# A change to a kernel

A Trainium2 kernel in raw Bass. Each change is traced through the code before it is run; then its result is given, and at the end why.

## The inputs

From the reference program:

~~~python
D_MODEL = 1024
BATCH = 1
SEQ = 1024
DEPTH = 2
DEC_BATCH = 8
DEC_SEQ = 8
PAST_LEN = 2048
PAGE_SIZE = 128
N_A = DEPTH // 2
N_B = DEPTH - N_A
D_RNN = D_MODEL
N_LRU_BLOCKS = 4
LRU_BW = D_RNN // N_LRU_BLOCKS
CONV_W = 4
C_GATE = 8.0
N_HEADS = 16
N_KV_HEADS = 4
HEAD_DIM = 64
GROUP = N_HEADS // N_KV_HEADS
WINDOW = 128
ATTN_BLOCK = WINDOW
N_BUCKETS = 32
MAX_DISTANCE = 128
D_FF = 3 * D_MODEL
FFN_CONV_W = 3
EPS = 1e-6
NEG_INF = -1e30
kernel_name = "yoco_rglru_swa_sink_convffn_step"
~~~

The reference program's inputs, by name, type and shape:

~~~text
x_prompt: float32 [1, 1024, 1024]
x_sample: float32 [8, 8, 1024]
state_lru_h: float32 [1, 8, 1024]
state_lru_conv: float32 [1, 8, 3, 1024]
state_ffn_conv: float32 [2, 8, 2, 3072]
cache_k_win: float32 [8, 128, 4, 64]
cache_v_win: float32 [8, 128, 4, 64]
a_norm: float32 [1, 1024]
a_w_in: float32 [1, 1024, 2048]
a_conv_w: float32 [1, 4, 1024]
a_conv_b: float32 [1, 1024]
a_gate_r_w: float32 [1, 4, 256, 256]
a_gate_r_b: float32 [1, 1024]
a_gate_i_w: float32 [1, 4, 256, 256]
a_gate_i_b: float32 [1, 1024]
a_lambda: float32 [1, 1024]
a_w_out: float32 [1, 1024, 1024]
kv_norm: float32 [1024]
w_kv: float32 [1024, 512]
b_kv: float32 [512]
k_norm: float32 [64]
b_norm: float32 [1, 1024]
w_q: float32 [1, 1024, 1024]
b_q: float32 [1, 1024]
q_norm: float32 [1, 64]
sinks: float32 [1, 16]
w_o: float32 [1, 1024, 1024]
b_o: float32 [1, 1024]
rel_bias: float32 [32, 16]
f_norm: float32 [2, 1024]
f_w_up: float32 [2, 1024, 6144]
f_conv_w: float32 [2, 3, 3072]
f_conv_b: float32 [2, 3072]
f_w_down: float32 [2, 3072, 1024]
~~~

## The kernel

This version passes the check below. Parts that the changes do not touch are left out, as marked.

~~~python
from contextlib import ExitStack
import numpy as np
import concourse.bass as bass
from concourse import mybir
P = 128
F32 = mybir.dt.float32
F32R = mybir.dt.float32r
ACT = mybir.ActivationFunctionType
ALU = mybir.AluOpType
AX_X = mybir.AxisListType.X
ds = bass.ds
D = 1024
SEQ = 1024
DEC_B = 8
DEC_T = 8
NS = DEC_B * DEC_T
T = SEQ + NS
KD = D // P
# ... lines 19 to 25 left out
HD = 64
WIN = 128
NB = SEQ // WIN
# ... lines 29 to 46 left out
(C_ANORM, C_CONVW, C_CONVB, C_RB, C_IB, C_LAM, C_KVN, C_BN, C_FN, C_BO, C_BQ, C_BKV, C_SCONV, C_SH) = \
# ... lines 48 to 54 left out
class Tally:
    def __init__(self, eng, sem):
        self.eng, self.sem, self.at = eng, sem, 0
    def mark(self, ins):
        ins.then_inc(self.sem, 1)
        self.at = self.at + 1
    def settle(self):
        self.eng.wait_ge(self.sem, self.at)
# ... lines 63 to 65 left out
def build(nc, A):
    with ExitStack() as ctx:
# ... lines 68 to 87 left out
        convin = take("convin", [P, 1120], F32)
        y = take("y", [P, T], F32)
        rstd = take("rstd", [P, T], F32)
# ... lines 91 to 100 left out
        qkn = take("qkn", [P, 2], F32)
# ... lines 102 to 114 left out
        qz = at("qz", [P, KD, T], F32, reg_h)
# ... lines 116 to 145 left out
        tr_act = sem("tr_act")
        tr_dve = sem("tr_dve")
        dve_seq = sem("dve_seq")
# ... lines 149 to 152 left out
        stat_sqrt = sem("stat_sqrt")
        xn_mult = sem("xn_mult")
        xn_hi = sem("xn_hi")
        xn_lo = sem("xn_lo")
# ... lines 157 to 194 left out
        hmean = sem("hmean")
        hroot = sem("hroot")
        hnorm = sem("hnorm")
        prep_tr = sem("prep_tr")
        prep_cp = sem("prep_cp")
        qs_ready = sem("qs_ready")
# ... lines 201 to 212 left out
        strip_in_sb = at("strip_in_sb", [BUCKETS + 1, FV + HEADS], F32, reg_h + (KD + 2) * T * 4)
        ksq = at("ksq", [P, T], F32, reg_h + (KD + 2) * T * 4 + 4 * 960)
        strip_sb2 = at("strip_sb2", [HEADS, FV], F32, reg_h + (KD + 2) * T * 4 + 4 * (FV + HEADS))
        def chunk(c):
            return ds(CHUNKS[c][0], CHUNKS[c][1])
        def bank(b, c):
            return ps[:, b, 0:CHUNKS[c][1]]
        def sp_view(buf, hist):
            w = SEQ + hist
            return buf[:, 0:w], buf[:, w:w + DEC_B * (DEC_T + hist)].rearrange("p (b t) -> p b t", b=DEC_B)
        def gate_tiles(c, m):
# ... lines 224 to 227 left out
            return tuple(z[:, ds(2 * c + 2 + i, 1), :].rearrange("p o t -> p (o t)") for i in range(2))
        def requests(ap):
            return ap.rearrange("p (b t) -> p b t", b=DEC_B)
        def w_cols(w, col):
            return w.rearrange("(k p) n -> p k n", p=P)[:, :, ds(col, P)]
        setup = [("x", tt, half) for tt in range(3) for half in range(2)]
        setup += [("x", tt, half) for tt in range(3, 6) for half in range(2)]
# ... lines 235 to 242 stand in the diff
            return 0 if v == 0 else 24 * v - 24 + sum(SQ_ACT)
        def job_out(job, bank_no):
            if job[0] == "p":
                h = job[1]
                return (ps[:, bank_no, 0:4 * NPROW].rearrange("p (k c) -> p k c", k=4), pcol[:, 4 * h:4 * h + 4, 0:NPROW])
# ... lines 248 to 257 left out
        n_set_act, n_set_dve = (NSET + 1) // 2, NSET // 2
        for g in range(3):
            m = 6 * (g + 1)
            TR_ACT_END.append(n_set_act + (m + 1) // 2)
            TR_DVE_END.append(n_set_dve + m // 2)
# ... lines 263 to 266 left out
        steps = [(a, e, b) for a in range(2) for e in range(2) for b in range(NB + 1)]
        NSTEP = len(steps)
# ... lines 269 to 304 left out
        def _(eng):
            def token_rows(tt):
                if tt < 8:
                    src, dst = A["x_prompt"][0, tt * P:(tt + 1) * P, :], xrows[:, tt, :]
                else:
                    src, dst = A["x_sample"].rearrange("b t d -> (b t) d"), xrows[0:NS, 8, :]
                eng.dma_start(dst, src).then_inc(rows_in[tt], 16)
            def parameter_rows():
# ... lines 313 to 321 left out
                for e in range(2):
                    for a in range(2):
                        dst = prow[14:15, a * 512:a * 512 + 512].rearrange("o (j e d) -> o j e d", j=4, e=2)[:, :, e, :]
                        eng.dma_start(dst, bq[:, a, e, :, :]).then_inc(prm_in, 16)
# ... lines 326 to 401 left out
            for t in range(KD):
                a, j, n, s = t // 4, t % 4, N_Q + t // 2, t % 2
                eng.wait_ge(lo_ready[s], n)
                for e in range(2):
                    dst = raw[s][:, :].rearrange("p (k e d) -> p k e d", k=KD, e=2)[:, :, e, :]
                    eng.dma_start(dst, wq[:, :, a, e, j, :]).then_inc(raw_ready[s], 16)
            def attention_data():
# ... lines 409 to 435 left out
                eng.dma_start(A["v_win_p"][0].rearrange("w h d -> w (h d)"), vt[:, NB - 1, :]).then_inc(win_out, 16)
            wo = A["w_o"][0].rearrange("(a e j d) n -> d a e j n", a=2, e=2, j=4)
            for t in range(KD):
# ... lines 439 to 442 left out
                for e in range(2):
                    for a in range(2):
                        dst = raw[s][HD * e:HD * e + HD, a * 512:a * 512 + 512].rearrange("p (j n) -> p j n", j=4)
                        eng.dma_start(dst, wo[:, a, e, :, t * P:(t + 1) * P]).then_inc(raw_ready[s], 16)
            ffn(1, N_F1)
            for g in range(3):
                eng.wait_ge(tr_dve, TR_DVE_END[g])
                eng.wait_ge(tr_act, TR_ACT_END[g])
                if g < 2:
                    dst = A["y_prompt"][0, 384 * g:384 * g + 384, :].rearrange("(i p) d -> p i d", p=P)
                    eng.dma_start(dst, yrows[:, 3 * g:3 * g + 3, :]).then_inc(y_out, 16)
                else:
                    dst = A["y_prompt"][0, 768:1024, :].rearrange("(i p) d -> p i d", p=P)
                    eng.dma_start(dst, yrows[:, 6:8, :]).then_inc(y_out, 16)
# ... lines 457 to 469 left out
        def _(pe):
            pe.wait_ge(const_ready, 4)
            def set_up(first, end):
                for m in range(first, end):
                    job, bk = setup[m], SET_BANK[m]
                    before_m = [i for i in range(m) if SET_BANK[i] == bk]
                    if before_m:
                        pe.wait_ge(tr_act if before_m[-1] % 2 == 0 else tr_dve, before_m[-1] // 2 + 1)
                    if job[0] == "p":
                        pe.wait_ge(prm_in, 16 * N_PRM)
                        for i in range(4):
                            k = 4 * job[1] + i
                            last = pe.transpose(ps[:, bk, i * NPROW:(i + 1) * NPROW], prow[:, k * P:(k + 1) * P],
                                                ident[NS:NS + NPROW, NS:NS + NPROW])
                    elif job[0] == "f":
                        pe.wait_ge(frm_in, 16 * N_FRM)
                        for i in range(12):
                            k = 12 * job[1] + i
                            last = pe.transpose(ps[:, bk, i * NFROW:(i + 1) * NFROW], frow[:, k * P:(k + 1) * P],
                                                ident[0:NFROW, 0:NFROW])
                    else:
                        _, tt, h = job
                        w = P if tt < 8 else NS
                        pe.wait_ge(rows_in[tt], 16)
                        for i in range(4):
                            k = 4 * h + i
                            last = pe.transpose(ps[:, bk, i * w:(i + 1) * w], xrows[0:w, tt, k * P:(k + 1) * P],
                                                ident[0:w, 0:w])
                    last.then_inc(tr_ready, 1)
# ... lines 499 to 517 left out
            def stats(v, c):
                if v == 0:
                    pe.wait_ge(sq_added, sum(SQ_ACT[:c + 1]))
# ... lines 521 to 523 left out
                if c == 2:
                    pe.wait_ge(stat_sqrt, 3 * v + 1)
                out = bank(6 + c % 2, c)
                last = pe.matmul(out, ones[:, :], t2[:, chunk(c)], start=True, stop=(v > 0))
                if v == 0:
                    last = pe.matmul(out, ones[:, :], convin[:, ds(384, CHUNKS[c][1])], start=False, stop=True)
                last.then_inc(stat_ready, 1)
            def first_pair(n, u, v, slots=None):
# ... lines 532 to 539 left out
                for c in range(3):
                    for s in range(2):
                        if c == 0:
                            pe.wait_ge(hi_ready[s], n + 1)
                            pe.wait_ge(lo_ready[s], n + 1)
                        piece(n, s, c, KD, nhi, nlo,
                              None if s else first_piece if v == 0 and c < 2 else normed(u))
                        if (c, s) == (0, 1) and v:
# ... lines 548 to 564 stand in the diff
                if first:
                    first_pair(0, 0, 0)
                else:
                    for s in range(2):
                        unit(4 * c, s, KD, nhi, nlo)
# ... lines 570 to 582 left out
            for ks in (range(KD - 2), range(KD - 2, KD)):
                for s in range(2):
                    if ks[0] == 0:
                        pe.wait_ge(hi_ready[s], N_OUT + 1)
                        pe.wait_ge(lo_ready[s], N_OUT + 1)
                    for c in range(3):
                        if ks[0] == 0:
                            pe.wait_ge(bank_free[3 * s + c], N_OUT)
                        for k in ks:
# ... lines 592 to 595 left out
                            w, out = ds(k * P, P), bank(3 * s + c, c)
# ... lines 597 to 641 left out
            def head_stat(i, c):
                pe.wait_ge(hsq, i + 1)
                if 3 * i + c >= 2:
                    pe.wait_ge(hroot, 3 * i + c - 1)
                src = ksq if i == 1 else y
                pe.matmul(bank(6 + (3 * i + c) % 2, c), blockones[:, :], src[:, chunk(c)], start=True, stop=True)\
                  .then_inc(hmean, 1)
# ... lines 649 to 651 left out
            def kv_slots(q):
                if q == 3:
                    pe.wait_ge(strip_in, 32)
                    pe.wait_ge(strip_one, 1)
                    pe.wait_ge(stat_sqrt, 8)
# ... lines 657 to 659 left out
            pe.wait_ge(stat_sqrt, 9)
# ... lines 661 to 663 left out
            for c in range(3):
                for s in range(2):
# ... lines 666 to 677 left out
                    else:
                        if q == 3:
                            pe.wait_ge(hroot, 6)
# ... lines 681 to 702 left out
            for m in range(3, 6):
                pe.wait_ge(bank_free[m], N_O)
                if m == 4:
                    pe.wait_ge(hnorm, 2)
                prep_job(m)
            head_stats(2 + KD - 1)
            pe.wait_ge(ck_in, 16)
            pe.wait_ge(hroot, 3 * (2 + KD))
            for m in range(6, len(jobs)):
                if m >= 8:
                    pe.wait_ge(prep_dve if (m - 8) % 2 else prep_cp, (m - 8) // 2 + 1)
# ... lines 714 to 724 stand in the diff
                    k0 = 0 if b > 0 else WIN
                    for j in range(4):
                        out = ps[:, 2 * (i % 2) + j // 2, (j % 2) * 256 + k0:(j % 2) * 256 + 256]
                        last = pe.matmul(out, qz[h0:h0 + HD, 4 * a + j, b * WIN:(b + 1) * WIN],
                                         kf[h0:h0 + HD, a, (b - 1) * WIN + k0:(b + 1) * WIN], start=True, stop=True)
# ... lines 730 to 736 stand in the diff
                                  start=True, stop=True)
                        last = pe.matmul(ps[o0:o0 + 32, 2 * (i % 2), c0 + WIN:c0 + LS], q, kf[h0:h0 + HD, a, new],
                                         start=True, stop=True)
                last.then_inc(sc_ready, 1)
            def transposes(i):
# ... lines 742 to 745 left out
                if b < NB:
# ... lines 747 to 757 left out
            def values(i):
                a, e, b = steps[i]
                h0, g = HD * e, 2 * a + e
# ... lines 761 to 764 left out
                col = ds(g * HD, HD)
                if b < NB:
                    for h in range(0 if b > 0 else 1, 2):
                        last = pe.matmul(ps[h0:h0 + HD, out, :], vt[:, b - 1 + h, col], pt[:, h, :],
                                         start=(h == 0 or b == 0), stop=(h == 1))
                else:
                    pe.wait_ge(cv_in, 16)
                    pe.wait_ge(vnew_in, 16 * DEC_B)
# ... lines 773 to 788 left out
            pe.wait_ge(sc_read, NSTEP)
            pe.wait_ge(pt_copied, NSTEP)
            pe.wait_ge(o_copied, NSTEP)
# ... lines 792 to 804 left out
            for m, (tt, h) in enumerate(ends):
                if m >= 8:
                    pe.wait_ge(tr_act if m % 2 == 0 else tr_dve,
# ... lines 808 to 814 left out
        def _(act):
            def set_up(first, end):
                for m in range(first, end, 2):
                    act.wait_ge(tr_ready, m + 1)
                    view, dst = job_out(setup[m], SET_BANK[m])
                    act.activation(dst, view, ACT.Copy).then_inc(tr_act, 1)
            def prep(n, s, cols, phase=""):
                act.wait_ge(raw_ready[s], raw_count_at(n, phase))
                wait(act, bank_ready[3 * s + 2], n)
                act.activation(whi[s][:, 0:cols], raw[s][:, 0:cols], ACT.Copy).then_inc(hi_ready[s], 1)
# ... lines 825 to 827 left out
            def square(v, k, c):
                act.wait_ge(sq_added, sq_base(v) + 3 * k + c - 2)
                act.activation(t1[:, chunk(c)], x[:, k, chunk(c)], ACT.Square).then_inc(sq_done, 1)
            def root(v, c):
                act.wait_ge(stat_ready, 3 * v + c + 1)
                act.activation(rstd[:, chunk(c)], bank(6 + c % 2, c), ACT.Sqrt, bias=epst[:, 0:1])\
                   .then_inc(stat_sqrt, 1)
            def norm_hi(u, v, chunks, between=None):
                for c in chunks:
                    w = CHUNKS[c][1]
                    for k in range(KD):
                        act.wait_ge(xn_mult, 24 * u + 8 * c + k + 1)
                        act.activation(nhi[:, k, chunk(c)], y[:, ds((k % 2) * 384, w)], ACT.Copy).then_inc(xn_hi, 1)
                        if between:
# ... lines 842 to 866 stand in the diff
                gp, gs = sp_view(convin, hist)
                wait(act, conv_done, convs)
                wait(act, stash_done, stashes)
                for c in range(3):
# ... lines 871 to 877 left out
            def lru_block(c, last):
                for s in range(2):
                    n, kt = 4 * c, 2 * c + s
                    evac_conv(s, n, 3, 2 * kt, kt)
                    prep(n + 1, s, KD * P)
# ... lines 883 to 886 left out
                for s in range(2):
                    n = 4 * c + 1
                    for ch in range(3):
# ... lines 890 to 892 left out
                        act.activation(z[:, ds(2 * c + s, 1), chunk(ch)], bank(b, ch).rearrange("p (o t) -> p o t", o=1),
                                       ACT.Gelu_apprx_tanh).then_inc(bank_free[b], 1)
                        if ch == 1:
                            prep(n + 1, s, 2 * P)
# ... lines 897 to 901 left out
                for m in range(2):
                    n, kt = 4 * c + 2 + m, 2 * c + m
                    for s, t, col in zip(range(2), gate_tiles(c, m), (C_RB, C_IB)):
                        for ch in range(3):
# ... lines 906 to 908 left out
                            act.activation(t[:, chunk(ch)], bank(b, ch), ACT.Sigmoid,
                                           bias=pcol[:, ds(kt, 1), col]).then_inc(bank_free[b], 1)
                            if ch == 1:
                                prep(n + 1, s, 2 * P if m == 0 else KD * P)
                for m in range(2):
# ... lines 914 to 917 left out
                    act.activation(rstd[:, :], t, ACT.Tanh, scale=sp[:, 0, ds(kt, 1)]).then_inc(tanh_done, 1)
                    apart()
                    act.wait_ge(tanh_done, kt + 1)
                    act.activation(t, t, ACT.Exp, scale=sp[:, 1, ds(kt, 1)]).then_inc(a_ready, 1)
# ... lines 922 to 929 left out
                act.activation(nhi[:, k, :], z[:, k, :], ACT.Copy).then_inc(z_hi, 1)
            def residual(n, i, v, last_cols, phase, last=False, u=None):
                for s in range(2):
                    for c in range(3):
# ... lines 934 to 940 stand in the diff
                        act.activation(t1[:, chunk(c)].rearrange("p (o t) -> p o t", o=1),
                                       x[:, ds(2 * i + s, 1), chunk(c)], ACT.Square).then_inc(sq_done, 1)
                    if not (last and s == 1):
                        prep(n + 1, s, last_cols, phase)
# ... lines 945 to 947 left out
            norm_hi(1, 1, [1, 2])
            def ffn(layer, n0, v, phase):
                def block_(b, last):
                    nb = n0 + b * (FB + KD // 2)
                    def tile(j, next_cols):
# ... lines 953 to 955 left out
                        prep(n + 1, 0, next_cols, phase)
                        act.wait_ge(conv_done, 2 * (KD + f) + 2)
                        act.activation(y[:, :], y[:, :], ACT.Gelu_apprx_tanh).then_inc(gelu_done, 1)
                        for c in range(3):
                            act.wait_ge(bank_free[3 + c], n + 1)
                            apart()
                            act.activation(hhi[:, ds(j, 1), chunk(c)], y[:, chunk(c)].rearrange("p (o t) -> p o t", o=1),
                                           ACT.Copy).then_inc(hhi_done, 1)
                        prep(n + 1, 1, next_cols, phase)
# ... lines 965 to 968 left out
                    if last and layer == 0:
                        with act.Fori(0, KD // 2 - 1) as i:
                            residual(nd + i, i, v, FB * P, phase)
# ... lines 972 to 982 left out
            def state_copy(layer, m):
                _, view, dst = state_jobs(layer)[m]
                act.wait_ge(fst_tr, STATE0[layer] + m + 1)
                act.activation(dst, view, ACT.Copy).then_inc(fst_cp, 1)
            def states_to_dram(layer):
# ... lines 988 to 991 left out
                if layer == 0:
                    for dst, lo, hi in ((A["lru_conv_p"][0, 0], 32, 35),
                                        (A["lru_conv_s"][0].rearrange("b w d -> (b w) d"), 0, 24),
                                        (A["lru_h_p"][0], 35, 36), (A["lru_h_s"][0], 24, 32)):
                        act.dma_start(dst, lout[lo:hi, :]).then_inc(states_out, 16)
            ffn(0, N_F0, 2, "")
            norm_hi(2, 2, [1, 2])
            def head_roots(i):
                for c in range(3):
                    act.wait_ge(hmean, 3 * i + c + 1)
                    if c == 0:
                        act.wait_ge(hnorm, i)
                    act.activation(convin[:, chunk(c)], bank(6 + (3 * i + c) % 2, c), ACT.Sqrt, bias=epst[:, 0:1])\
                       .then_inc(hroot, 1)
            def kv_out(m, s, c):
                b = 3 * s + c
                dst = kf[:, s, chunk(c)] if m == 0 else (t1, t2)[s][:, chunk(c)]
# ... lines 1009 to 1055 left out
            def prep_out(ms):
                for m in ms:
                    if m % 2 == 0:
                        _, view, dst = jobs[m]
                        act.wait_ge(prep_tr, m + 1)
                        act.activation(dst, view, ACT.Copy).then_inc(prep_cp, 1)
            for t in range(KD):
# ... lines 1063 to 1071 left out
                act.wait_ge(hmean, 3 * (2 + t))
                act.activation(y[:, :], qz[:, t, :], ACT.Square).then_inc(hsq, 1)
# ... lines 1074 to 1110 left out
            act.wait_ge(win_out, 16 * (4 + 2 * DEC_B))
            for k in range(KD):
                act.wait_ge(o_copied, NSTEP)
                act.activation(nhi[:, k, :], qz[:, k, :], ACT.Copy).then_inc(z_hi, 1)
# ... lines 1115 to 1117 left out
            norm_hi(4, 3, [1, 2])
# ... lines 1119 to 1122 left out
            for m in range(len(ends)):
                if m % 2 == 0:
                    act.wait_ge(tr_ready, NSET + m + 1)
                    view, dst = end_out(m)
                    act.activation(dst, view, ACT.Copy).then_inc(tr_act, 1)
            act.wait_ge(states_out, 16 * 8)
        @block.vector
        def _(dve):
# ... lines 1131 to 1133 left out
            seq.mark(dve.memset(blockones[:, :], 0.0))
            seq.settle()
            dve.memset(blockones[0:HD, 0:HD], 1.0 / HD)
            dve.memset(blockones[HD:P, HD:P], 1.0 / HD).then_inc(const_ready, 1)
            def set_up(first, end):
                for m in range(first + 1, end, 2):
                    dve.wait_ge(tr_ready, m + 1)
                    view, dst = job_out(setup[m], SET_BANK[m])
                    dve.tensor_copy(dst, view).then_inc(tr_dve, 1)
            def prep(n, s, cols):
                dve.wait_ge(hi_ready[s], n + 1)
                dve.tensor_tensor(wlo[s][:, 0:cols], raw[s][:, 0:cols], whi[s][:, 0:cols].bitcast(F32), ALU.subtract)\
                   .then_inc(lo_ready[s], 1)
            def recip(v, c):
                dve.wait_ge(stat_sqrt, 3 * v + c + 1)
                seq.mark(dve.reciprocal(rstd[:, chunk(c)], rstd[:, chunk(c)]))
            def norm(u, gain, v, chunks, between=None):
                order = [(c, k) for c in chunks for k in range(KD)]
                for j in range(len(order) + 1):
                    i = 8 * order[0][0] + j
                    if j < len(order):
                        c, k = order[j]
                        if k == 0 and v is not None:
                            seq.settle()
                        if i >= 2:
                            dve.wait_ge(xn_lo, 24 * u + i - 1)
                        dve.scalar_tensor_tensor(y[:, ds((k % 2) * 384, CHUNKS[c][1])], x[:, k, chunk(c)],
                                                 pcol[:, k, gain:gain + 1], rstd[:, chunk(c)], ALU.mult, ALU.mult)\
                           .then_inc(xn_mult, 1)
                    if j >= 1:
                        c, k = order[j - 1]
                        dve.wait_ge(xn_mult, 24 * u + i)
                        dve.wait_ge(xn_hi, 24 * u + i)
                        dve.tensor_tensor(nlo[:, k, chunk(c)], y[:, ds((k % 2) * 384, CHUNKS[c][1])],
# ... lines 1168 to 1174 stand in the diff
                dve.wait_ge(tr_dve, SET_END[c] // 2)
                wait(dve, stat_ready, c)
                w = CHUNKS[c][1]
                part, total = convin[:, 0:w], convin[:, 384:384 + w]
                for k in range(SQ_ACT[c], KD):
                    seq.mark(dve.tensor_tensor(part if k > SQ_ACT[c] else total, x[:, k, chunk(c)], x[:, k, chunk(c)], ALU.mult))
                    seq.settle()
                    if k > SQ_ACT[c]:
                        ins = dve.tensor_tensor(total, total, part, ALU.add)
                        if k < KD - 1:
                            seq.mark(ins)
                            seq.settle()
                        else:
                            ins.then_inc(sq_dve, 1)
            set_up(0, SET_END[0])
# ... lines 1190 to 1204 stand in the diff
            seq.mark(dve.tensor_scalar(spt[:, 2, :], lam, -1.0, 0.0, ALU.mult, ALU.max))
            seq.mark(dve.tensor_scalar(spt[:, 3, :], lam, 0.0, None, ALU.max))
            seq.settle()
            dve.tensor_tensor(spt[:, 0, :], spt[:, 2, :], spt[:, 3, :], ALU.add).then_inc(sp_ready, 1)
            dve.wait_ge(sp_exp, 1)
            seq.mark(dve.tensor_scalar(spt[:, 0, :], spt[:, 1, :], 2.0, None, ALU.add))
            seq.settle()
            seq.mark(dve.reciprocal(spt[:, 0, :], spt[:, 0, :]))
            seq.settle()
            seq.mark(dve.tensor_tensor(spt[:, 0, :], spt[:, 0, :], spt[:, 1, :], ALU.mult))
            seq.settle()
            seq.mark(dve.tensor_tensor(spt[:, 1, :], spt[:, 0, :], spt[:, 0, :], ALU.mult))
            seq.settle()
            terms = 9
            seq.mark(dve.tensor_scalar(spt[:, 3, :], spt[:, 1, :], 1.0 / (2 * terms + 1), 1.0 / (2 * terms - 1),
                                       ALU.mult, ALU.add))
            seq.settle()
            for i in range(terms - 2, -1, -1):
                seq.mark(dve.tensor_tensor(spt[:, 3, :], spt[:, 3, :], spt[:, 1, :], ALU.mult))
                seq.settle()
                seq.mark(dve.tensor_scalar(spt[:, 3, :], spt[:, 3, :], 1.0 / (2 * i + 1), None, ALU.add))
                seq.settle()
            seq.mark(dve.tensor_tensor(spt[:, 3, :], spt[:, 3, :], spt[:, 0, :], ALU.mult))
            seq.settle()
            seq.mark(dve.scalar_tensor_tensor(spt[:, 3, :], spt[:, 3, :], 2.0, spt[:, 2, :], ALU.mult, ALU.add))
            seq.settle()
            seq.mark(dve.tensor_scalar(sp[:, 0, :], spt[:, 3, :], C_GATE, None, ALU.mult))
            seq.mark(dve.tensor_scalar(sp[:, 1, :], spt[:, 3, :], -C_GATE, None, ALU.mult))
            seq.settle()
            def conv(taps, hist, w, b, hists, free_banks, n, before):
                gp, gs = sp_view(convin, hist)
# ... lines 1236 to 1240 left out
                for i in range(taps):
                    t = taps - 1 - i
                    for o, g, m in ((yp, gp[:, t:t + SEQ], "p"), (ys, gs[:, :, t:t + DEC_T], "s")):
                        if i == 0:
                            ins = dve.tensor_scalar(o, g, w(t), b, ALU.mult, ALU.add)
                        else:
                            ins = dve.scalar_tensor_tensor(o, g, w(t), o, ALU.mult, ALU.add)
# ... lines 1248 to 1253 left out
            def lru_block(c, last, start):
# ... lines 1255 to 1268 left out
                for m in range(2):
# ... lines 1270 to 1280 left out
                    dve.scalar_tensor_tensor(y[:, :], y[:, :], 1.0, rstd[:, :], ALU.add, ALU.mult).then_inc(one_a2, 1)
                    first1, first2 = (requests(t[:, SEQ:T])[:, :, 0] for t in (ta, tb))
                    h0 = pcol[:, ds(kt, 1), C_SH:C_SH + DEC_B].rearrange("p o b -> p (o b)")
                    seq.mark(dve.tensor_tensor(h0a[:, :], first1, h0, ALU.mult))
                    seq.settle()
                    seq.mark(dve.tensor_scalar(first1, first1, 0.0, None, ALU.mult))
                    dve.wait_ge(root_ready, kt + 1)
                    seq.mark(dve.tensor_tensor(tb, tb, y[:, :], ALU.mult))
                    seq.settle()
                    seq.mark(dve.tensor_tensor(first2, first2, h0a[:, :], ALU.add))
                    seq.settle()
                    dve.tensor_tensor_scan(tb, ta, tb, 0.0, ALU.mult, ALU.add).then_inc(scan_done, 1)
                    if last:
                        dve.wait_ge(scan_done, kt + 1)
                        dve.wait_ge(z_ready, kt)
                        zt = z[:, ds(kt, 1), :].rearrange("p o t -> p (o t)")
                        dve.tensor_tensor(zt, zt, tb, ALU.mult).then_inc(z_ready, 1)
# ... lines 1298 to 1306 left out
                dve.wait_ge(z_hi, k + 1)
                dve.wait_ge(hlast_done, KD)
                dve.tensor_tensor(nlo[:, k, :], z[:, k, :], nhi[:, k, :].bitcast(F32), ALU.subtract).then_inc(z_lo, 1)
            def residual(n, i, next_cols, bias_col=None, last=False, v=None, u=None, gain=None):
                for s in range(2):
# ... lines 1312 to 1318 stand in the diff
                        if bias_col is None:
                            ins = dve.tensor_tensor(xt, bank(b, c), xt, ALU.add)
                        else:
                            ins = dve.scalar_tensor_tensor(xt, bank(b, c), pcol[:, ds(2 * i + s, 1), bias_col], xt,
                                                           ALU.add, ALU.add)
                        ins.then_inc(bank_free[b], 1)
                    if not last and not (v is not None and s == 1):
                        prep(n + 1, s, next_cols)
            with dve.Fori(0, KD // 2 - 1) as i:
                residual(N_OUT + i, i, KD * P)
            residual(N_F0 - 1, KD // 2 - 1, KD * P, v=1, u=1, gain=C_FN)
            norm(1, C_FN, 1, [1, 2])
            FT_MARKS = 2 * (FFN_W - 1)
            def ffn(layer, n0):
                start = seq.at
                def block_(b):
                    nb = n0 + b * (FB + KD // 2)
                    def tile(j, next_cols):
# ... lines 1337 to 1341 left out
                        conv(FFN_W, 2, lambda t: fcol[:, ds(f, 1), col + F_W + t], fcol[:, ds(f, 1), col + F_B],
                             KD + g + 1, (0, 1, 2), n, lambda: prep(n + 1, 0, next_cols))
                        dve.wait_ge(gelu_done, g + 1)
                        for c in range(3):
                            dve.wait_ge(bank_ready[3 + c], n + 1)
                            dve.tensor_tensor(y[:, chunk(c)], bank(3 + c, c), y[:, chunk(c)], ALU.mult)\
                               .then_inc(bank_free[3 + c], 1)
                        for c in range(3):
# ... lines 1350 to 1353 left out
                            dve.tensor_tensor(lt, y[:, chunk(c)], ht, ALU.subtract).then_inc(hlo_done, 1)
# ... lines 1355 to 1368 left out
                residual(nd, KD // 2 - 1, KD * P, last=(layer == 1), v=2 if layer == 0 else None, u=2,
                         gain=C_KVN)
            ffn(0, N_F0)
            dve.memset(strip_in_sb[BUCKETS:BUCKETS + 1, FV:FV + HEADS], 1.0).then_inc(strip_one, 1)
            norm(2, C_KVN, 2, [1, 2])
            def head_norm(i, tile_, gain):
                for c in range(3):
                    dve.wait_ge(hroot, 3 * i + c + 1)
                    seq.mark(dve.reciprocal(convin[:, chunk(c)], convin[:, chunk(c)]))
                seq.settle()
                dve.scalar_tensor_tensor(tile_, tile_, qkn[:, gain:gain + 1], convin[:, 0:T], ALU.mult, ALU.mult)\
                   .then_inc(hnorm, 1)
            for s in range(2):
                prep(N_KV + 1, s, KD * P)
            for s in range(2):
                head_norm(s, kf[:, s, :], 1)
            dve.wait_ge(hmean, 3)
            for c in range(3):
                for s in range(2):
                    dve.wait_ge(bank_ready[3 * s + c], N_Q)
                norm(3, C_BN, None, [c], lambda k: prep(N_Q, 0, KD * P) if (c, k) == (0, 6) else None)
                if c == 0:
                    prep(N_Q, 1, KD * P)
            jobs = prep_jobs()
            for t in range(KD):
                if t == KD - 1:
                    head_norm(2 + t - 1, qz[:, t - 1, :], 0)
                prep(N_Q + t // 2 + 1, t % 2, KD * P)
                if t < KD - 2:
# ... lines 1398 to 1405 stand in the diff
            def before_exp(i):
                a, e, b = steps[i]
                g = 2 * a + e
                st = stat[:, :, 4 * (i % NPB):4 * (i % NPB) + 4]
                dve.wait_ge(sc_ready, i + 1)
                if i >= NPB:
                    dve.wait_ge(pt_ready, i - NPB + 1)
                if i % (NB + 1) == 0:
# ... lines 1414 to 1419 stand in the diff
                    w = pb[i % NPB][:, :, k0:]
                    bs = bias[:, 4 * g:4 * g + 4, k0:]
                    sk = sinkb[:, 4 * g:4 * g + 4]
                    dve.scalar_tensor_tensor(w, sc, SCALE, bs, ALU.mult, ALU.add).then_inc(sc_read, 1)
                else:
                    m = 2
                    w = pb[i % NPB][:, :, :].rearrange("p a b -> p (a b)")[:, 0:2 * LS].rearrange("p (h s) -> p h s", h=2)
                    for h in range(2):
                        ins = dve.scalar_tensor_tensor(w[:, h, :], ps[:, 2 * (i % 2), h * LS:(h + 1) * LS], SCALE,
                                                       sbias[:, g, :], ALU.mult, ALU.add)
                    ins.then_inc(sc_read, 1)
                dve.wait_ge(sc_read, i + 1)
                seq.mark(dve.tensor_reduce(st[:, 0, 0:m], w, AX_X, ALU.max))
                seq.settle()
                if b < NB:
                    seq.mark(dve.tensor_tensor(st[:, 0, 0:m], st[:, 0, 0:m], sk, ALU.max))
                    seq.settle()
                    seq.mark(dve.tensor_tensor(st[:, 4, 0:m], sk, st[:, 0, 0:m], ALU.subtract))
                else:
                    seq.mark(dve.tensor_scalar(st[:, 0, 0:m], st[:, 0, 0:m], sinks_s[:, g:g + 1], None, ALU.max))
                    seq.settle()
                    seq.mark(dve.tensor_scalar(st[:, 4, 0:m], st[:, 0, 0:m], -1.0, sinks_s[:, g:g + 1], ALU.mult,
                                               ALU.add))
                dve.tensor_scalar(st[:, 1, 0:m], st[:, 0, 0:m], -1.0, None, ALU.mult).then_inc(max_ready, 1)
            def after_exp(i):
                a, e, b = steps[i]
                st = stat[:, :, 4 * (i % NPB):4 * (i % NPB) + 4]
                m = 4 if b < NB else 2
                dve.wait_ge(exp_done, i + 1)
                seq.mark(dve.tensor_tensor(st[:, 5, 0:m], st[:, 2, 0:m], st[:, 3, 0:m], ALU.add))
                seq.settle()
                dve.reciprocal(st[:, 6, 0:m], st[:, 5, 0:m]).then_inc(inv_ready, 1)
            def take_out(i):
                a, e, b = steps[i]
                h0 = HD * e
                dve.wait_ge(o_ready, i + 1)
                src = ps[h0:h0 + HD, 6 + i % 2, :]
                if b < NB:
                    dst = qz[h0:h0 + HD, 4 * a:4 * a + 4, b * WIN:(b + 1) * WIN]
                    dve.tensor_copy(dst, src.rearrange("p (j q) -> p j q", j=4)).then_inc(o_copied, 1)
                else:
# ... lines 1461 to 1477 stand in the diff
            for k in range(KD):
                dve.wait_ge(z_hi, KD + k + 1)
                dve.tensor_tensor(nlo[:, k, :], qz[:, k, :], nhi[:, k, :].bitcast(F32), ALU.subtract).then_inc(z_lo, 1)
            with dve.Fori(0, KD // 2 - 1) as i:
                residual(N_O + i, i, KD * P, bias_col=C_BO)
            residual(N_F1 - 1, KD // 2 - 1, KD * P, bias_col=C_BO, v=3, u=4, gain=C_FN + 1)
            norm(4, C_FN + 1, 3, [1, 2])
            ffn(1, N_F1)
            for m in range(len(ends)):
                if m % 2 == 1:
                    dve.wait_ge(tr_ready, NSET + m + 1)
                    view, dst = end_out(m)
                    dve.tensor_copy(dst, view).then_inc(tr_dve, 1)
        @block.gpsimd
        def _(pool):
            seq = Tally(pool, pool_seq)
            seq.mark(pool.memset(ident[:, :], 0.0))
            seq.settle()
            pool.affine_select(out=ident[:, :], in_=ident[:, :], compare_op=ALU.not_equal, fill=1.0, base=0,
                               pattern=[[-1, P]], channel_multiplier=1).then_inc(const_ready, 1)
            def sum_squares(v):
                for c in range(3):
                    seq.mark(pool.memset(t2[:, chunk(c)], 0.0))
                seq.settle()
                with pool.Fori(0, KD) as k:
                    for c in range(3):
                        pool.wait_ge(sq_done, sq_base(v) + 3 * k + c + 1)
                        pool.wait_ge(sq_added, sq_base(v) + 3 * k + c - 2)
                        pool.tensor_tensor(t2[:, chunk(c)], t2[:, chunk(c)], t1[:, chunk(c)], ALU.add)\
                            .then_inc(sq_added, 1)
            for i, (c, k) in enumerate((c, k) for c in range(3) for k in range(SQ_ACT[c])):
                t = t1[:, ds((i % 2) * 384, CHUNKS[c][1])]
                pool.wait_ge(sq_done, i + 1)
                if k == 0:
                    pool.tensor_copy(t2[:, chunk(c)], t).then_inc(sq_added, 1)
                else:
                    pool.wait_ge(sq_added, i)
                    pool.tensor_tensor(t2[:, chunk(c)], t2[:, chunk(c)], t, ALU.add).then_inc(sq_added, 1)
            pool.wait_ge(tr_act, n_set_act)
            pool.wait_ge(tr_dve, n_set_dve)
# ... lines 1518 to 1529 left out
            def lru_block(c, last):
# ... lines 1531 to 1540 left out
                for m in range(2):
# ... lines 1542 to 1544 left out
                    if not last:
                        zt = z[:, ds(kt, 1), :].rearrange("p o t -> p (o t)")
                        pool.tensor_tensor(zt, zt, h, ALU.mult).then_inc(z_ready, 1)
                    pool.tensor_copy(lstash[:, ds(kt, 1), 35:36], h[:, SEQ - 1:SEQ].rearrange("p (o t) -> p o t", o=1))
                    pool.tensor_copy(lstash[:, ds(kt, 1), 24:32].rearrange("p o b -> p (o b)"),
                                     requests(h[:, SEQ:T])[:, :, DEC_T - 1]).then_inc(hlast_done, 1)
# ... lines 1551 to 1572 left out
            for i in range(NSTEP):
# ... lines 1574 to 1581 left out
                pool.tensor_tensor(w, w, inv.broadcast_to([P, m, w.shape[2]]), ALU.mult).then_inc(p_ready, 1)
            pool.wait_ge(z_hi, KD + 1)
            pool.wait_ge(o_copied, NSTEP)
# ... lines 1585 to 1605 left out
def kernel(**inputs):
# ... lines 1607 to 1612 left out
    for name, a in [*inputs.items(), ("onehot", onehot_strip())]:
        a = _np.ascontiguousarray(a)
        arrays[f"in_{name}"] = a
        A[name] = nc.dram_tensor(f"in_{name}", a.shape, _mybir.dt.from_np(a.dtype), kind="ExternalInput").ap()
    for name, shape in _OUTS:
        A[name] = nc.dram_tensor(f"out_{name}", shape, _mybir.dt.float32, kind="ExternalOutput").ap()
# ... lines 1619 to 1621 left out
~~~

## The check

Each version is built for the chip and then run in the instruction-level simulator with its race detector on. The run must end, and the outputs must be finite and agree with the reference within bounds. A version can fail by a data race, a semaphore race, a deadlock, NaN or inf, wrong values, a read of memory that it has not written, or a refusal by the build. The simulator fills memory that was never written with NaN and refuses most reads of bytes that still belong to an earlier tile. The race detector takes semaphore waits and drains, with what follows from them, as order. Queue order serves between TensorE's matmuls and transposes, except in the row-tile case below; on another engine it does not order a compute instruction's write after an earlier compute instruction's read, whatever the distance. It also counts as data races, when nothing orders them, two engines on one PSUM bank and 32-partition quadrant, reads included; two matmuls from different row tiles of one tiling mode into one bank and quadrant; and two Pool instructions in which different Q7 cores both read or both write the same 16 partitions, the cores being counted from each operand's start partition. A wait on an engine's compute instruction covers its earlier compute instructions. Most reads of SBUF or PSUM bytes last written under another tensor's name are refused, padding included.

## Change 1, to the kernel above

~~~diff
--- before.py
+++ after.py
@@ -235,8 +235,8 @@
         setup += [("p", half) for half in range(2)]
         setup += [("x", tt, half) for tt in range(6, 9) for half in range(2)]
         setup += [("f", half) for half in range(2)]
-        SET_BANK = [0, 1, 2, 3, 4, 5] + [0, 1, 2, 3, 4, 5] + [0, 1] + [2, 1, 4, 5, 2, 1] + [4, 5]
-        SET_END = [6, 14, 22]
+        SET_BANK = [0, 1, 2, 3, 4, 5] + [0, 1, 2, 3, 4, 5] + [0, 1] + [2, 1, 4, 5, 2, 1] + [6, 7]
+        SET_END = [6, 14, 20]
         SQ_ACT = [4, 6, 6]
         NSET = len(setup)
         def sq_base(v):
@@ -548,17 +548,22 @@
                             stats(v, 2)
                         if slots:
                             slots(2 * c + s)
-                        if (v, c, s) == (0, 0, 1):
+                        if (v, c, s) == (0, 0, 0):
                             set_up(SET_END[1], SET_END[2])
-                            pe.wait_ge(tr_act, n_set_act)
-                            pe.wait_ge(tr_dve, n_set_dve)
+                        elif (v, c, s) == (0, 0, 1):
+                            pe.wait_ge(tr_act, SET_END[2] // 2)
+                            pe.wait_ge(tr_dve, SET_END[2] // 2)
+                        elif (v, c, s) == (0, 1, 1):
+                            pe.wait_ge(stat_sqrt, 3)
+                            set_up(SET_END[2], NSET)
             def normed(u):
                 def before(c, k):
                     if k % 2 == 0:
                         pe.wait_ge(xn_lo, 24 * u + 8 * c + k + 2)
                 return before
-            set_up(0, SET_END[1])
+            set_up(0, SET_END[1] - 2)
             stats(0, 0)
+            set_up(SET_END[1] - 2, SET_END[1])
             pe.wait_ge(tr_act, SET_END[1] // 2)
             pe.wait_ge(tr_dve, SET_END[1] // 2)
             def lru_block(c, first=False):
@@ -714,11 +719,14 @@
                 prep_job(m)
             pe.wait_ge(prep_cp, len(jobs) // 2)
             pe.wait_ge(prep_dve, len(jobs) // 2)
-            pe.wait_ge(hnorm, 2 + KD)
-            pe.wait_ge(qs_ready, 2)
+            pe.wait_ge(hnorm, 2 + KD // 2)
             def scores(i):
                 a, e, b = steps[i]
                 h0 = HD * e
+                if i == NSTEP // 2:
+                    pe.wait_ge(hnorm, 2 + KD)
+                if b == NB:
+                    pe.wait_ge(qs_ready, a + 1)
                 if i >= 2:
                     pe.wait_ge(sc_read, i - 1)
                 if b < NB:
@@ -730,7 +738,7 @@
                 else:
                     for r in range(DEC_B):
                         new = ds(SEQ + r * DEC_T, DEC_T)
-                        q = convin[h0:h0 + HD, ds(256 * a + 32 * r, 32)]
+                        q = rstd[h0:h0 + HD, ds(256 * a + 32 * r, 32)]
                         o0 = 32 * (r % 4)
                         c0 = LS * (r // 4)
                         pe.matmul(ps[o0:o0 + 32, 2 * (i % 2), c0:c0 + WIN], q, kct[h0:h0 + HD, a, r * WIN:(r + 1) * WIN],
@@ -842,25 +850,32 @@
                             between(k)
                         if k == (3 if v else 5) and c < 2 and v is not None and (v, c) != (0, 0):
                             root(v, c + 1)
-            def squares_in(c):
+            def squares_in(c, ks):
                 act.wait_ge(tr_act, SET_END[c] // 2)
                 act.wait_ge(tr_dve, SET_END[c] // 2)
-                for k in range(SQ_ACT[c]):
+                for k in ks:
                     i = sum(SQ_ACT[:c]) + k
                     wait(act, sq_added, i - 1 if i >= 2 else 0)
                     act.activation(t1[:, ds((i % 2) * 384, CHUNKS[c][1])], x[:, k, chunk(c)], ACT.Square)\
                        .then_inc(sq_done, 1)
             set_up(0, SET_END[0])
-            squares_in(0)
-            set_up(SET_END[0], SET_END[1])
+            squares_in(0, range(SQ_ACT[0]))
+            set_up(SET_END[0], SET_END[1] - 2)
             root(0, 0)
-            squares_in(1)
-            prep(0, 0, KD * P)
-            prep(0, 1, KD * P)
-            norm_hi(0, 0, [0], lambda k: root(0, 1) if k == 6 else None)
+            set_up(SET_END[1] - 2, SET_END[1])
+            def first_chunk_in(k):
+                if k == 0:
+                    prep(0, 0, KD * P)
+                if k < SQ_ACT[1]:
+                    squares_in(1, [k])
+                if k == SQ_ACT[1]:
+                    prep(0, 1, KD * P)
+                    root(0, 1)
+            norm_hi(0, 0, [0], first_chunk_in)
             set_up(SET_END[1], SET_END[2])
-            norm_hi(0, 0, [1], lambda k: squares_in(2) if k == 3 else None)
+            norm_hi(0, 0, [1], lambda k: squares_in(2, range(SQ_ACT[2])) if k == 3 else None)
             norm_hi(0, 0, [2])
+            set_up(SET_END[2], NSET)
             act.wait_ge(sp_ready, 1)
             act.activation(spt[:, 1, :], spt[:, 0, :], ACT.Exp, scale=-1.0).then_inc(sp_exp, 1)
             def evac_conv(s, n, hist, convs, stashes):
@@ -934,7 +949,7 @@
                         if last and s == 1 and c == 1:
                             root(v, 0)
                         if last and s == 1 and c == 2:
-                            norm_hi(u, v, [0], lambda k: prep(n + 1, 1, last_cols, phase) if k == 3 else None)
+                            norm_hi(u, v, [0], lambda k: prep(n + 1, 1, last_cols, phase) if k == 5 else None)
                         act.wait_ge(bank_free[3 * s + c], n + 1)
                         act.wait_ge(sq_added, sq_base(v) + 6 * i + 3 * s + c - 2)
                         apart()
@@ -1168,7 +1183,7 @@
                                           nhi[:, k, chunk(c)].bitcast(F32), ALU.subtract).then_inc(xn_lo, 1)
                         if between:
                             between(k)
-                        if k == 5 and c < 2 and v:
+                        if k == KD - 1 and c < 2 and v:
                             recip(v, c + 1)
             def squares_in(c):
                 dve.wait_ge(tr_act, SET_END[c] // 2)
@@ -1190,15 +1205,22 @@
             squares_in(0)
             set_up(SET_END[0], SET_END[1])
             recip(0, 0)
-            squares_in(1)
-            prep(0, 0, KD * P)
-            prep(0, 1, KD * P)
-            norm(0, C_ANORM, 0, [0])
+            def first_chunk_in(k):
+                if k == 0:
+                    prep(0, 0, KD * P)
+                elif k == 2:
+                    squares_in(1)
+                elif k == KD - 1:
+                    prep(0, 1, KD * P)
+            dve.wait_ge(tr_act, SET_END[1] // 2)
+            dve.wait_ge(tr_dve, SET_END[1] // 2)
+            norm(0, C_ANORM, 0, [0], first_chunk_in)
             recip(0, 1)
             set_up(SET_END[1], SET_END[2])
             norm(0, C_ANORM, 0, [1], lambda k: squares_in(2) if k == 3 else None)
             recip(0, 2)
             norm(0, C_ANORM, 0, [2])
+            set_up(SET_END[2], NSET)
             dve.wait_ge(sq_dve, 3)
             seq.mark(dve.memset(convin[:, 0:CONV_W - 1], 0.0))
             lam = pcol[:, :, C_LAM]
@@ -1312,7 +1334,7 @@
                     for c in range(3):
                         if v is not None and s == 1 and c == 2:
                             recip(v, 0)
-                            norm(u, gain, v, [0], lambda k: prep(n + 1, 1, next_cols) if k == 5 else None)
+                            norm(u, gain, v, [0], lambda k: prep(n + 1, 1, next_cols) if k == KD - 1 else None)
                         b = 3 * s + c
                         dve.wait_ge(bank_ready[b], n + 1)
                         xt = x[:, ds(2 * i + s, 1), chunk(c)].rearrange("p o t -> p (o t)")
@@ -1398,8 +1420,6 @@
                     head_norm(2 + t, qz[:, t, :], 0)
             dve.wait_ge(strip_out, 16)
             for m in range(1, len(jobs), 2):
-                if m == 7:
-                    head_norm(2 + KD - 1, qz[:, KD - 1, :], 0)
                 _, view, dst = jobs[m]
                 dve.wait_ge(prep_tr, m + 1)
                 dve.tensor_copy(dst, view).then_inc(prep_dve, 1)
@@ -1414,6 +1434,8 @@
                     dve.wait_ge(bias_in[g], 16)
                 if i == NB:
                     dve.wait_ge(sbias_in, 16 * 16)
+                if i == 2:
+                    dve.wait_ge(hmean, 3 * (2 + KD))
                 if b < NB:
                     m, k0 = 4, (0 if b > 0 else WIN)
                     sc = ps[:, 2 * (i % 2):2 * (i % 2) + 2, :].rearrange("p a (j s) -> p (a j) s", j=2)[:, :, k0:]
@@ -1461,17 +1483,32 @@
                     dst = qz[h0:h0 + HD, 4 * a:4 * a + 4, SEQ:T].rearrange("p j (r t) -> p j r t", r=DEC_B)
                     dve.tensor_copy(dst, src[:, 0:32 * DEC_B].rearrange("p (r j t) -> p j r t", r=DEC_B, j=4))\
                        .then_inc(o_copied, 1)
-            dve.wait_ge(hnorm, 2 + KD)
-            for a in range(2):
+            def request_queries(a):
                 src = qz[:, 4 * a:4 * a + 4, SEQ:T].rearrange("p j (r t) -> p r j t", r=DEC_B)
-                dst = convin[:, 256 * a:256 * a + 256].rearrange("p (r j t) -> p r j t", r=DEC_B, j=4)
+                dst = rstd[:, 256 * a:256 * a + 256].rearrange("p (r j t) -> p r j t", r=DEC_B, j=4)
                 dve.tensor_copy(dst, src).then_inc(qs_ready, 1)
+            dve.wait_ge(hnorm, 2 + KD // 2)
+            request_queries(0)
             dve.wait_ge(sink_in, 16 * 17)
+            def last_query_tile(i):
+                t = 2 + KD - 1
+                if i < 3:
+                    dve.wait_ge(hroot, 3 * t + i + 1)
+                    seq.mark(dve.reciprocal(convin[:, chunk(i)], convin[:, chunk(i)]))
+                elif i == 3:
+                    seq.settle()
+                    dve.scalar_tensor_tensor(qz[:, KD - 1, :], qz[:, KD - 1, :], qkn[:, 0:1], convin[:, 0:T],
+                                             ALU.mult, ALU.mult).then_inc(hnorm, 1)
+                elif i == 4:
+                    dve.wait_ge(hnorm, 2 + KD)
+                    request_queries(1)
             before_exp(0)
             for i in range(NSTEP):
                 if i + 1 < NSTEP:
                     before_exp(i + 1)
                 after_exp(i)
+                if i >= 1:
+                    last_query_tile(i - 1)
                 if i >= 1:
                     take_out(i - 1)
             take_out(NSTEP - 1)
~~~

### Trace

**Step 1. The hunks, in order.**
- `SET_BANK`/`SET_END`: the two "f" jobs move to banks 6 and 7; the third set-up group ends at 20, not 22.
- PE `first_pair`: `set_up(14, 20)` moves to (0,0,0). Waits of 10 on `tr_act` and `tr_dve` stand at (0,0,1). `set_up(20, 22)` comes at (0,1,1) behind `stat_sqrt` 3. `stats(0, 0)` now runs before jobs 12 and 13.
- PE `scores`: `hnorm` and `qs_ready` waits are split, and the request queries are read from `rstd` instead of `convin`.
- ACT set-up: `squares_in(c, ks)` is interleaved with the chunk 0 norm, together with preps and `root(0, 1)`.
- ACT `residual`: its prep callback moves from k 3 to k 5.
- DVE `norm`: `recip(v, c + 1)` moves from k 5 to k 7 (`KD - 1`).
- DVE set-up: `squares_in(1)` and the preps move into the chunk 0 norm; job 21 comes after chunk 2.
- DVE `residual`: its prep moves from k 5 to k 7.
- DVE attention: the last `head_norm` is split over steps, request queries go to `rstd`, and a `hmean` wait is added.

**Step 2. Do the new set-up banks collide?** Jobs 14..19 use banks 2, 1, 4, 5, 2, 1. When they are issued, piece (0,0) has used bank 0, and piece (0,1) will use bank 3. Job 15 on bank 1 waits for job 13 (`tr_dve` 7), and job 19 waits for job 15 (`tr_dve` 8). Piece (1,0) writes bank 1 only after `pe.wait_ge(tr_dve, SET_END[2] // 2)`, which is 10 and covers job 19. Job 20 on bank 6 and job 21 on bank 7 have an empty `before_m`, but `pe.wait_ge(stat_sqrt, 3)` puts all three roots' reads of banks 6 and 7 ahead of them. The next use of those banks under v = 1 follows `sq_added`, which Pool increments after its own `n_set_act` and `n_set_dve` waits.

**Step 3. Can the interleaved start deadlock?** On ACT, at k = 0, prep(0,0) gives `hi_ready[0]`. DVE prep(0,0) at its own k = 0 gives `lo_ready[0]`, so PE enters piece (0,0). ACT squares for k 0..5 bring `sq_done` to 10, and Pool follows with `sq_added` 10. DVE `squares_in(1)` after k 2 waits `stat_ready` 1, which is already met by `root(0, 0)`'s producer. ACT at k 6 issues prep(0,1), then `root(0, 1)`, which needs `stat_ready` 2.

The place where `first_piece` issues `stats(0, 1)` is left out. The old ACT code also ran that root at k 6, and neither the squares nor the DVE k 2 work needs more from PE. DVE prep(0,1) after k 7 waits for `hi_ready[1]`, which ACT gave at k 6. No cycle appears.

**Step 4. Is `pcol` written before the first norm reads it?** The "p" jobs are 12 (ACT) and 13 (DVE). DVE waits `tr_act` 7 and `tr_dve` 7 before `norm(0, C_ANORM, 0, [0], first_chunk_in)`. That closes it.

**Step 5. The moved reciprocal, v = 0.** `recip(v, c + 1)` inside `norm` is guarded by `and v`, so v = 0 never runs it. The explicit `recip(0, 1)` and `recip(0, 2)` stand between the norm calls, and each next norm settles at k = 0.

**Step 6. The moved reciprocal, v = 1, chunk 0.** `norm(u, gain, v, [0], ...)` has 8 entries, and j runs 0..8. At j = 8 there is no multiply. The low part of (0,7) runs, then the prep, then `recip(1, 1)`. The following `norm(1, C_FN, 1, [1, 2])` starts with (1,0), where k = 0 gives `seq.settle()`. Chunk 1 therefore reads a finished reciprocal.

**Step 7. The moved reciprocal, v = 1, from chunk 1 to chunk 2.** Here `order` has 16 entries: (1,0)..(1,7), (2,0)..(2,7). Each trip first issues the multiply of `order[j]`, then the low part of `order[j - 1]`, then tests k of `order[j - 1]`.
- j = 6, old code: the low part of (1,5), then `recip(1, 2)`. The multiply of (2,0) at j = 8 settled behind it.
- j = 8, new code: `c, k = order[8]` = (2,0). `seq.settle()` waits for earlier marks, but `recip(1, 2)` is not yet among them. The `scalar_tensor_tensor` then reads `rstd[:, chunk(2)]`.
- Still j = 8: `c, k = order[7]` = (1,7). Its low part is issued, and now k == KD - 1 and c = 1, so `recip(1, 2)` reads and overwrites `rstd[:, chunk(2)]`.
- j = 9: the multiply of (2,1) has k = 1, so no settle, and it reads `rstd[:, chunk(2)]`.

**Step 8. Is there any order between the (2,0) multiply and the reciprocal?** With i = 8 + 8 = 16 and u = 1, the low part waits `xn_mult` 24 + 16 = 40. Multiply (1,7) is increment 40 and (2,0) is 41, so its completion is not covered. The `xn_hi` wait of 40 covers (1,7) as well. `recip` itself waits only `stat_sqrt` 3·1 + 2 + 1 = 6, an ACT increment independent of (2,0). The reciprocal's write thus has no order after the earlier read, and queue order on this engine does not supply one.

**Step 9. Is the (2,1) read ordered after the reciprocal?** At j = 9, i = 17, its wait is `xn_lo` 24 + 16 = 40. The low part of (1,7) is increment 40, issued before the reciprocal. The reciprocal increments only `dve_seq`, through `seq.mark`, and no settle comes before (2,1). This is a same-engine read after write with no wait. The Trainium skill's VectorE page says that the DRAIN does not make such a read safe.

**Step 10. Does ACT's root also race the (2,0) read?** ACT runs `root(1, 2)` after the copy of (1,3). DVE at j = 7 has waited `xn_hi` 39, the copy of (1,6), which comes later on ACT. The root is ordered, so (2,0) sees the square root rather than its inverse. Values would also be wrong, but the two unordered accesses sit in the same place.

**Step 11. The remaining hunks.** Moving the preps in `residual` to ACT k 5 and DVE k 7 keeps ACT ahead. In attention, `hnorm` 6 covers query tiles 0..3 for a = 0. `scores(18)` waits `hnorm` 10, which `last_query_tile(3)` gives at loop trip 4. Step 8 waits `qs_ready` 1, and step 26 waits 2. `before_exp(2)` waits `hmean` 30 before `qz` tile 7 is rewritten. No earlier fault is visible here.

**Step 12. Ranking.** The first fault met is in `norm(1, C_FN, 1, [1, 2])`: the (2,0) multiply and `recip(1, 2)` on `rstd` chunk 2, then the (2,1) read. It lies in program order on every schedule, with no wait to close it, and repeats at v = 2 and 3. The race detector should report it before any output comparison sees the wrong scale. The forecast is a data race.

Verdict before the run: it fails with a data race (chance of passing: 4 in 100).

### Result

The version failed with a data race.

~~~text
RaceCondition: Single-core race (core 0)
READ(rstd_62) without proper synchronization with prior op WRITE(rstd_62) which is DVE instruction #359, but this READ is only synchronized with DVE instructions through #358.
Prior Instruction I-10336 : DVE Reciprocal wait:S[stat_sqrt]>=6 out=[dt.float32@rstd_62_set+768:[[1088, 128], [1, 320]]] in=[dt.float32@rstd_62_set+768:[[1088, 128], [1, 320]]]  update:S[dve_seq]++1
Current Instruction I-10338 : DVE TensorScalarPtr wait:S[xn_lo]>=40 out=[dt.float32@y_61_set+384:[[1088, 128], [1, 320]]] in=[dt.float32@x_49_set+1856:[[8704, 128], [1, 320]], dt.float32@pcol_65_set+63:[[416, 128], [1, 1]], dt.float32@rstd_62_set+768:[[1088, 128], [1, 320]]] op0=AluOpType.mult reverse0=False op1=AluOpType.mult reverse1=False apply_transpose=False is_tensor_scalar_addr=False is_scalar_tensor_tensor=True is_tensor_tensor_scan=False negate_second_output=False  update:S[xn_mult]++1
~~~

## Trying a fix

Steps 7 and 9 found it: I-10336 is `recip(1, 2)` (`stat_sqrt` 6), and I-10338 is the (2,1) multiply, placed by `y` offset 384 and `xn_lo` 40. The repair marks that reciprocal before the (2,0) multiply's `seq.settle()`; `KD - 2` is the latest value of the `k` test that does so.

~~~diff
--- before.py
+++ after.py
@@ -1184,5 +1184,5 @@
                         if between:
                             between(k)
-                        if k == KD - 1 and c < 2 and v:
+                        if k == KD - 2 and c < 2 and v:
                             recip(v, c + 1)
             def squares_in(c):
~~~

At j = 7 the low part of (1,6) precedes `recip(1, 2)`; at j = 8 the settle covers that mark before (2,0) reads chunk 2. The same order holds for v = 2 and 3. The root's place on ACT and all counts stay, so no new wait cycle appears. The set-up part already ran clean; the remaining risk is the attention hunks, where `rstd` and the late `head_norm` rest partly on left-out lines. Chance of passing: 88 in 100.

The patched version passed the check.

The run confirms that the pair is gone and that no second fault stood behind it; the patched version was not run on a chip. The patch cures the fault. It gives up one k of the moved reciprocal's delay and keeps the other hunks, none of which was tested alone. `KD - 2` is the latest value for this test; a call at the head of trip j = 8, before `seq.settle()`, would also serve.

## Why change 1 failed

The deciding rule comes from the message, the check's description and the Trainium skill's VectorE page: on this engine a read needs a wait, or an explicit drain, that covers the earlier write.

In the passing kernel `k == 5` put the reciprocal at j = 6, and the settle at j = 8 covered it.

A chip would be harmed: even in program order the (2,0) multiply reads the square root instead of its inverse (not run).

The trace in hindsight. The forecast was right. Steps 7 and 9 decided it, and they hold.

The (2,0) read against the reciprocal's write, named in step 8 and placed first in step 12, is not in the message, so the run does not confirm that pair. The patched version has neither it nor the stale scale of step 10, since its reciprocal precedes every multiply of the chunk.

Step 3 left the place of `stats(0, 1)` open, because those lines are left out. The patched version keeps that start and passed, which settles that it does not deadlock in the check.

To carry over. When a producer moves later in a software-pipelined loop, list which trip issues the first consumer and which trip holds the settle. Here the multiply runs one item ahead of the low part, so "after k 7" already lies past the next chunk's k = 0 settle.
